# A change to a kernel

A Trainium2 kernel in raw Bass for eight cores. Each change is traced through the code before it is run; then its result is given, and at the end why.

## The inputs

From the reference program:

~~~python
D_MODEL = 1024
BATCH = 32
SEQ = 256
DEPTH = 2
DEC_BATCH = 4
DEC_SEQ = 2048
PAST_LEN = 256
GRID_W = 64
HEAD_DIM = 128
N_Q_HEADS = 4
N_KV_HEADS = 2
Q_PER_KV = N_Q_HEADS // N_KV_HEADS
ATTN_WIDTH = N_Q_HEADS * HEAD_DIM
KV_WIDTH = N_KV_HEADS * HEAD_DIM
WINDOW = 128
BLOCK = 128
ATTN_SCALE = HEAD_DIM ** -0.5
ROPE_BASE = 10000.0
NEG_INF = -1e30
RNN_WIDTH = 512
RNN_BLOCKS = 8
RNN_BLOCK_W = RNN_WIDTH // RNN_BLOCKS
CONV_W = 4
CONV_PAD_LEFT = 2
LRU_C = 8.0
AB_IN_WIDTH = ATTN_WIDTH + 2 * KV_WIDTH + 2 * RNN_WIDTH
AB_SPLITS = (ATTN_WIDTH, ATTN_WIDTH + KV_WIDTH, ATTN_WIDTH + 2 * KV_WIDTH, ATTN_WIDTH + 2 * KV_WIDTH + RNN_WIDTH)
AB_MIX_WIDTH = ATTN_WIDTH + RNN_WIDTH
CHUNK = 128
SGU_WIDTH = D_MODEL
SGU_GROUPS = 8
SGU_GROUP_W = SGU_WIDTH // SGU_GROUPS
N_EXPERTS = 16
EXPERT_FF = 2048
EC_FACTOR = 2
N_EVEN = (DEPTH + 1) // 2
N_ODD = DEPTH // 2
ALPHA = (2 * DEPTH) ** 0.25
BETA = (8 * DEPTH) ** -0.25
LN_EPS = 1e-6
def setup_inputs(seed: int = 0) -> dict:
    key = jax.random.key(seed)
    ks = iter(jax.random.split(key, 64))
    f32 = jnp.float32
    def nrm(shape, std):
        return jax.random.normal(next(ks), shape, f32) * std
    def gain(shape):
        return 1.0 + nrm(shape, 0.02)
    a_init = jax.random.uniform(next(ks), (N_EVEN, 2, RNN_WIDTH), f32, minval=0.9, maxval=0.999) ** (1.0 / LRU_C)
    return {
        "x_prompt": nrm((BATCH, SEQ, D_MODEL), 1.0),
        "x_sample": nrm((DEC_BATCH, DEC_SEQ, D_MODEL), 1.0),
        "cache_k": nrm((DEC_BATCH, N_EVEN, PAST_LEN, N_KV_HEADS, HEAD_DIM), 1.0),
        "cache_v": nrm((DEC_BATCH, N_EVEN, PAST_LEN, N_KV_HEADS, HEAD_DIM), 1.0),
        "state_rglru": nrm((DEC_BATCH, N_EVEN, 2, RNN_WIDTH), 0.5),
        "c": nrm((DEC_BATCH, D_MODEL), 1.0),
        "c_ctx": nrm((D_MODEL,), 1.0),
        "mod_w": nrm((DEPTH, D_MODEL, 6 * D_MODEL), 0.5 * D_MODEL ** -0.5),
        "mod_b": nrm((DEPTH, 6 * D_MODEL), 0.02),
        "ln_mix_g": gain((DEPTH, D_MODEL)),
        "ln_mix_b": nrm((DEPTH, D_MODEL), 0.02),
        "ln_ffn_g": gain((DEPTH, D_MODEL)),
        "ln_ffn_b": nrm((DEPTH, D_MODEL), 0.02),
        "ab_in_w": nrm((N_EVEN, D_MODEL, AB_IN_WIDTH), D_MODEL ** -0.5),
        "attn_sink": nrm((N_EVEN, N_Q_HEADS), 0.5),
        "rnn_conv_w": nrm((N_EVEN, CONV_W, RNN_WIDTH), CONV_W ** -0.5),
        "rnn_conv_b": nrm((N_EVEN, RNN_WIDTH), 0.02),
        "lru_wa": nrm((N_EVEN, 2, RNN_BLOCKS, RNN_BLOCK_W, RNN_BLOCK_W), RNN_BLOCK_W ** -0.5),
        "lru_ba": nrm((N_EVEN, 2, RNN_WIDTH), 0.05),
        "lru_wx": nrm((N_EVEN, 2, RNN_BLOCKS, RNN_BLOCK_W, RNN_BLOCK_W), RNN_BLOCK_W ** -0.5),
        "lru_bx": nrm((N_EVEN, 2, RNN_WIDTH), 0.05),
        "lru_lambda": jnp.log(a_init) - jnp.log1p(-a_init),
        "ab_out_w": nrm((N_EVEN, AB_MIX_WIDTH, D_MODEL), BETA * AB_MIX_WIDTH ** -0.5),
        "sgu_in_w": nrm((N_ODD, D_MODEL, 2 * SGU_WIDTH), D_MODEL ** -0.5),
        "sgu_in_b": nrm((N_ODD, 2 * SGU_WIDTH), 0.02),
        "sgu_ln_g": gain((N_ODD, SGU_WIDTH)),
        "sgu_ln_b": nrm((N_ODD, SGU_WIDTH), 0.02),
        "sgu_spatial_w": nrm((N_ODD, SGU_GROUPS, CHUNK, CHUNK), 0.5 * CHUNK ** -0.5),
        "sgu_spatial_b": 1.0 + nrm((N_ODD, SGU_GROUPS, CHUNK), 0.1),
        "sgu_out_w": nrm((N_ODD, SGU_WIDTH, D_MODEL), BETA * SGU_WIDTH ** -0.5),
        "router_w": nrm((DEPTH, D_MODEL, N_EXPERTS), D_MODEL ** -0.5),
        "moe_w1": nrm((DEPTH, N_EXPERTS, D_MODEL, EXPERT_FF), D_MODEL ** -0.5),
        "moe_w3": nrm((DEPTH, N_EXPERTS, D_MODEL, EXPERT_FF), D_MODEL ** -0.5),
        "moe_w2": nrm((DEPTH, N_EXPERTS, EXPERT_FF, D_MODEL), BETA * EXPERT_FF ** -0.5),
    }
~~~

## The kernel

This version passes the check below. Parts that the changes do not touch are left out, as marked.

~~~python
import numpy as np
from contextlib import ExitStack
import concourse.bass as bass
import concourse.mybir as mybir
from concourse.bass_utils import run_bass_kernel_spmd
F32 = mybir.dt.float32
BF16 = mybir.dt.bfloat16
U32 = mybir.dt.uint32
AF = mybir.ActivationFunctionType
ALU = mybir.AluOpType
AX = mybir.AxisListType
P = 128
T = 2048
D = 1024
NT = 16
KC = 8
NEGM = -30000.0
ALPHA = 4.0 ** 0.25
LN_EPS = 1e-6
ATTN_SCALE = 128.0 ** -0.5
NE = 16
GRP = 2
NIT = NT * 2
VR = {}
NV = 0
for _n, _k in ([('c', 8)] + [(f'modb{l}_{i}', 8) for l in range(2) for i in range(2)]
               + [('convw', 16), ('convb', 4), ('ba', 8), ('bx', 8), ('lam', 8), ('h0', 8), ('sgub_u', 8),
# ... lines 28 to 31 left out
RR = {}
# ... lines 33 to 39 left out
NR = len(RR)
class Region:
    def __init__(self, nc, base, size):
        self.nc, self.base, self.size, self.top = nc, base, size, 0
    def alloc(self, name, shape, dt):
        off = (self.top + 63) // 64 * 64
        n = int(np.prod(shape[1:]))
        nb = n * (2 if dt == BF16 else 4)
        assert off + nb <= self.size, f"{name}: {off + nb} > {self.size}"
        self.top = off + nb
        t = self.nc.alloc_sbuf_tensor_at(name, [shape[0], n], dt, offset=self.base + off)
        ap = t[:, :]
        if len(shape) == 3:
            ap = ap.rearrange("p (a b) -> p a b", b=shape[2])
        elif len(shape) == 4:
            ap = ap.rearrange("p (a b c) -> p a b c", b=shape[2], c=shape[3])
        return ap
    def sub(self, size):
        off = (self.top + 63) // 64 * 64
        assert off + size <= self.size
        self.top = off + size
        return Region(self.nc, self.base + off, size)
class Count:
    def __init__(self, sem):
        self.sem, self.n = sem, 0
    def up(self):
        self.n += 1
        return 1
class Piece:
    def __init__(self, src, shape, slot, nth):
        self.src, self.shape, self.slot, self.nth = src, shape, slot, nth
def build_program():
    nc = bass.Bass("TRN2", target_bir_lowering=False)
    def din(name, shape):
        return nc.dram_tensor(name, list(shape), F32, kind="ExternalInput").ap()
# ... lines 75 to 87 left out
    spwT_d = din("spwT", [128, 8 * 128])
    sgu_out_w = din("sgu_out_w", [D, D])
    router_w = din("router_w", [2, D, NE])
    moe_w1 = din("moe_w1", [2, NE, D, 2 * D])
    moe_w3 = din("moe_w3", [2, NE, D, 2 * D])
    moe_w2 = din("moe_w2", [2, NE, 2 * D, D])
    y_d = nc.dram_tensor("y", [T, D], F32, kind="ExternalOutput").ap()
    kv_d = nc.dram_tensor("kv_out", [T, 512], F32, kind="ExternalOutput").ap()
    st_d = nc.dram_tensor("st_out", [8, 1024], F32, kind="ExternalOutput").ap()
    es = ExitStack()
    with es:
        base = (int(nc.sbuf_base) + 63) // 64 * 64
        A = Region(nc, base, int(nc.sbuf_usable_end) - base)
        ps = [es.enter_context(nc.psum_tensor(f"ps{i}", [P, 512], F32))[:, :] for i in range(8)]
        def sem(name):
            return es.enter_context(nc.semaphore(name))
        identf = A.alloc('identf', [P, 128], F32)
        identb = A.alloc('identb', [P, 128], BF16)
# ... lines 106 to 122 left out
        p2r = A.sub(32768)
        hT = Region(nc, p2r.base, p2r.size).alloc('hT', [P, 8, T], BF16)
        xm_tok = Region(nc, p2r.base, p2r.size).alloc('xm_tok', [P, NT, D], BF16)
# ... lines 126 to 130 left out
        def over(region):
            return Region(nc, region.base + (region.top + 63) // 64 * 64, region.size - (region.top + 63) // 64 * 64)
        def vcol(name, j=0, n=1):
            b = VR[name][0] + j
            return Vc[:, b:b + n]
        carry, ctxb = (vcol('flags', j) for j in range(2))
        kcap, slot0 = vcol('route', 0), vcol('route', 1)
        def wslot(p):
            ap = slots[p.slot][:, 0:p.shape[1] * p.shape[2]]
            return ap.rearrange("p (a b) -> p a b", b=p.shape[2])
        pieces = {}
        held = [0] * 6
        def piece(tag, W2d, c0, ncols, slot):
            kc = W2d.shape[0] // 128
            src = W2d.rearrange("(kc p) n -> p kc n", p=128)[:, :, c0:c0 + ncols]
            pieces[tag] = Piece(src, [P, kc, ncols], slot, held[slot])
            held[slot] += 1
        def moe_pieces(l, ring):
            j = 0
            for e_ in range(NE):
                for fg in range(4):
                    for nm in ('w1', 'w3', 'w2'):
                        s = ring[j % 6]
                        if nm == 'w2':
                            src = moe_w2[l, e_, fg * 512:(fg + 1) * 512, :].rearrange("(fc p) d -> p fc d", p=128)
                            pieces[f'{nm}_{l}_{e_}_{fg}'] = Piece(src, [P, 4, D], s, held[s])
                            held[s] += 1
                        else:
                            W = moe_w1 if nm == 'w1' else moe_w3
                            piece(f'{nm}_{l}_{e_}_{fg}', W[l, e_], fg * 512, 512, s)
                        j += 1
        for i in range(2):
            for h in range(2):
# ... lines 164 to 196 left out
        w_used = [sem(f'w_used{s}') for s in range(6)]
        def wfull(p):
            return w_full[p.slot], 16 * (p.nth + 1)
        def wused(p):
            return w_used[p.slot], p.nth + 1
        def issue(e, last):
            while True:
                tag = order[issued[0]]
                p = pieces[tag]
                if p.nth > 0:
                    e.wait_ge(w_used[p.slot], p.nth)
                e.dma_start(out=wslot(p), in_=p.src).then_inc(w_full[p.slot], 16)
                issued[0] += 1
                if tag == last:
                    return
# ... lines 212 to 214 left out
        def meet(e, name):
            nstage[name] += 1
            e.drain().then_inc(stage_end, 1)
            e.wait_ge(stage_end, 5 * nstage[name])
# ... lines 219 to 227 left out
        def pe_cols(e, l):
            for i in range(2):
                for h in range(2):
                    p = pieces[f'modc{l}_{i}_{h}']
                    w = wslot(p)
                    e.wait_ge(*wfull(p))
                    for oc in range(4):
                        col = i * 8 + h * 4 + oc
                        for kc in range(KC):
                            mm = e.matmul(ps[0][:, col:col + 1], w[:, kc, oc * 128:(oc + 1) * 128], sc[:, kc:kc + 1],
                                          start=kc == 0, stop=kc == KC - 1)
                    mm.then_inc(w_used[p.slot], 1)
        def dve_cols(e, dv, l):
            for i in range(2):
                e.wait_ge(*wused(pieces[f'modc{l}_{i}_1']))
                e.wait_ge(*wused(pieces[f'modc{l}_1_1']))
                e.tensor_tensor(out=modc[:, l, 8 * i:8 * i + 8], in0=ps[0][:, 8 * i:8 * i + 8], in1=vcol(f'modb{l}_{i}', 0, 8),
                                op=ALU.add).then_inc(dv.sem, dv.up())
            e.wait_ge(dv.sem, dv.n)
            e.tensor_scalar(out=modc[:, l, 8:16], in0=modc[:, l, 8:16], scalar1=1.0, scalar2=None,
                            op0=ALU.add).then_inc(cols_ok, 1)
        def sp_row(e, name, key, dst):
            nrow[key] += 1
            e.dma_start(out=dst, in_=rowsrc[RR[name]:RR[name] + 1, :].partition_broadcast(P)).then_inc(row_ld[key], 16)
        def pe_row(e, l, i):
            at = rows_at[f'{l}_{i}']
            for h in range(2):
                p = pieces[f'modr{l}_{i}_{h}']
                w = wslot(p)
                e.wait_ge(*wfull(p))
                if at > 0:
                    e.wait_ge(row_add, at + h - 1)
                for kc in range(KC):
                    mm = e.matmul(ps[1 + h], scB[:, kc, :], w[:, kc, :], start=kc == 0, stop=kc == KC - 1)
                mm.then_inc(w_used[p.slot], 1)
        def dve_row(e, dv, l, i, dst, key, nth, plus1=False):
            e.wait_ge(row_ld[key], 16 * nth)
            for h in range(2):
                e.wait_ge(*wused(pieces[f'modr{l}_{i}_{h}']))
                e.tensor_tensor(out=dst[:, h * 512:(h + 1) * 512], in0=dst[:, h * 512:(h + 1) * 512], in1=ps[1 + h],
                                op=ALU.add).then_inc(row_add, 1)
            if plus1:
                e.wait_ge(row_add, rows_at[f'{l}_{i}'] + 2)
                e.tensor_scalar(out=dst, in0=dst, scalar1=1.0, scalar2=None, op0=ALU.add).then_inc(dv.sem, dv.up())
# ... lines 272 to 324 left out
        ln_var, ln_std, ln_nrm, ln_xn, ln_g, ln_b = (sem(f'ln_{k}') for k in ('var', 'std', 'nrm', 'xn', 'g', 'b'))
        class LN:
            def __init__(self, nth, nth_b=0):
                self.at, self.at_b = NT * nth, NT * nth_b
# ... lines 329 to 341 left out
        def act_ln(e, L, tc, st, xn, src):
            s = st[:, 16 * (tc % 2):16 * (tc % 2) + 16]
            e.wait_ge(ln_var, L.at + tc + 1)
            e.activation(out=s[:, 14:15], in_=s[:, 13:14], func=AF.Sqrt, bias=LN_EPS, scale=1.0).then_inc(ln_std, 1)
            e.wait_ge(ln_nrm, L.at + tc + 1)
            if tc >= 2:
                e.wait_ge(ln_b, L.at_b + tc - 1)
            e.activation(out=xn, in_=src, func=AF.Identity, bias=s[:, 15:16], scale=s[:, 14:15]).then_inc(ln_xn, 1)
        ep = {}
        for l in range(2):
            ep[l] = {k: sem(f'ep{l}_{k}') for k in ('mm', 'gm', 'sum')}
# ... lines 353 to 385 left out
        def pool_epilogue(e, gp, l, rows):
            L = ep[l]['ln']
            for tc in range(NT):
                xn = xnb[tc % 2]
                e.wait_ge(ln_g, L.at + tc + 1)
                e.tensor_tensor(out=xres[:, tc, :], in0=xn, in1=rows['lnb'], op=ALU.add).then_inc(gp.sem, gp.up())
                e.wait_ge(gp.sem, gp.n)
                e.tensor_tensor(out=xn, in0=xres[:, tc, :], in1=rows['s4p'], op=ALU.mult).then_inc(gp.sem, gp.up())
                e.wait_ge(gp.sem, gp.n)
                e.tensor_tensor(out=xm_tok[:, tc, :], in0=xn, in1=rows['s3'], op=ALU.add).then_inc(ln_b, 1)
        m_r = Region(nc, P4.base, P4.size)
        g5 = m_r.alloc('g5', [P, D], F32)
        flng = m_r.alloc('ffn_lng', [P, D], F32)
        flnb = m_r.alloc('ffn_lnb', [P, D], F32)
        gT = m_r.alloc('gT', [P, 2, NE], F32)
        idxT = m_r.alloc('idxT', [P, 2, NE], F32)
        pos = m_r.alloc('pos', [P, 2, 128], F32)
        tokv = m_r.alloc('tokv', [P, 2, 128, 5], BF16)
        rt_r, ex_r, fl_r = over(m_r), over(m_r), over(m_r)
        xmT = [rt_r.alloc(f'xmT{i}', [P, 8, 128], BF16) for i in range(2)]
# ... lines 406 to 417 left out
        yg = [ex_r.alloc(f'yg{i}', [P, GRP, 2, D], BF16) for i in range(2)]
        sel = ex_r.alloc('sel', [P, NT, 256], BF16)
        xgT = [ex_r.alloc(f'xgT{i}', [P, 8, 256], BF16) for i in range(2)]
        hid = [ex_r.alloc(f'hid{i}', [P, 4, 256], BF16) for i in range(2)]
        s1 = [ex_r.alloc(f'silu{i}', [P, 256], F32) for i in range(2)]
        selT = [ex_r.alloc(f'selT{i}', [P, GRP * 2, 128], BF16) for i in range(2)]
        fst = fl_r.alloc('ffn_st', [P, 32], F32)
        fxn = [fl_r.alloc(f'ffn_xn{i}', [P, D], F32) for i in range(2)]
        per = {'tr': NT, 'xt': NT, 'lg': NT, 'sub': 1, 'exp': 1, 'affn': 2, 'atr': 2, 'cnt': 45, 'tot': 15, 'tie': 2, 'toff': 1, 'tkn': 1,
               'soff': 1, 'slot': 1, 'str': 1, 'split': 6, 'gi': NE, 'gie': 2 * NE, 'selb': NT * NE, 'gat': KC * NE, 'gev': KC * NE,
               'hmm': 16 * NE, 'silu': 16 * NE, 'hid': 16 * NE, 'stb': NT * NE // GRP, 'smm': 2 * NT * NE // GRP,
               'sadd': 2 * NT * NE // GRP, 'ymm': 3 * NE, 'yev': 4 * NE}
        msem = {k: sem(f'moe_{k}') for k in per}
        ffn_ln = [LN(1, 1), LN(4, 3)]
        def moe_at(l):
            return lambda k, n: (msem[k], l * per[k] + n)
        def psb(i):
            return ps[i].bitcast(BF16)
        NB = NT // (GRP * 4)
        NCONST = 6 + 45
        def pe_prog(e):
            e.wait_ge(vec_ld, 16)
# ... lines 440 to 593 left out
            def sgu_a(tc):
                for half in range(2):
                    if tc == 0:
                        e.wait_ge(*wfull(wv[half]))
                        e.wait_ge(u_ev, 31 + half - 2)
                    else:
                        e.wait_ge(sv_add, 2 * tc - 1 + half)
                    for kc in range(KC):
                        mm = e.matmul(ps[half], hT[:, kc, tc * 128:(tc + 1) * 128], wslot(wv[half])[:, kc, :], start=kc == 0, stop=kc == KC - 1)
                    mm.then_inc(sv_mm, 1)
# ... lines 604 to 629 left out
        def pe_moe(e, l):
# ... lines 631 to 656 left out
            e.matmul(ps[6][:, 16:17], grp_before, fewb[:, 2:3], start=True, stop=True).then_inc(msem['soff'], 1)
            e.wait_ge(*q('slot', 1))
            for h in range(2):
                mm = e.transpose(ps[3][:, 256 + h * 128:256 + (h + 1) * 128], place[:, h * 128:(h + 1) * 128], identf)
            mm.then_inc(msem['str'], 1)
            meet(e, 'pe')
            free = {6: q('str', 1), 7: q('str', 1)}
            nsc = [0]
            def scatter(grp, tc):
                i = nsc[0]
                nsc[0] += 1
                e.wait_ge(*q('stb', i + 1))
                for dh in range(2):
                    e.wait_ge(*free[6 + dh])
                    if tc == 0:
                        e.wait_ge(*q('yev', 4 * GRP * (grp + 1)))
                    for k in range(GRP * 2):
                        mm = e.matmul(ps[6 + dh], selT[tc % 2][:, k, :], yg[grp % 2][:, k // 2, k % 2, dh * 512:(dh + 1) * 512],
                                      start=k == 0, stop=k == GRP * 2 - 1)
                    mm.then_inc(msem['smm'], 1)
                    free[6 + dh] = q('sadd', 2 * i + dh + 1)
            def slot_values(e_):
                e.wait_ge(*free[7])
                for jc in range(2):
                    for tc in range(NT):
                        if jc == 0:
                            e.wait_ge(*q('selb', NT * e_ + tc + 1))
                        mm = e.matmul(ps[7][:, jc * 8:jc * 8 + 5], sel[:, tc, jc * 128:(jc + 1) * 128],
                                      tokv[:, tc % 2, (tc // 2) * NE + e_, :], start=tc == 0, stop=tc == NT - 1)
                mm.then_inc(msem['gi'], 1)
                free[7] = q('gie', 2 * (e_ + 1))
            def gather(e_):
                for dc in range(KC):
                    b = 6 + dc % 2
                    e.wait_ge(*free[b])
                    for tc in range(NT):
                        mm = e.matmul(ps[b][:, 0:256], xm_tok[:, tc, dc * 128:(dc + 1) * 128], sel[:, tc, :], start=tc == 0, stop=tc == NT - 1)
                    mm.then_inc(msem['gat'], 1)
                    free[b] = q('gev', KC * e_ + dc + 1)
            e.wait_ge(*q('split', 6))
            slot_values(0)
            gather(0)
            for e_ in range(NE):
                grp = e_ // GRP
                for fg in range(4):
                    p1, p3, p2 = (pieces[f'{nm}_{l}_{e_}_{fg}'] for nm in ('w1', 'w3', 'w2'))
                    slot = (e_ % GRP) * 4 + fg
                    e.wait_ge(*wfull(p1))
                    if fg == 0:
                        e.wait_ge(*q('gev', KC * (e_ + 1)))
                    for fc in range(4):
                        i = (4 * e_ + fg) * 4 + fc
                        b = 4 + fc % 2
                        if i >= 2:
                            e.wait_ge(*q('hid', i - 1))
                        for dc in range(KC):
                            mm = e.matmul(ps[b][:, 0:256], wslot(p1)[:, dc, fc * 128:(fc + 1) * 128], xgT[e_ % 2][:, dc, :],
# ... lines 714 to 718 left out
                        for dc in range(KC):
                            mm = e.matmul(ps[b][:, 256:512], wslot(p3)[:, dc, fc * 128:(fc + 1) * 128], xgT[e_ % 2][:, dc, :],
                                          start=dc == 0, stop=dc == KC - 1)
                        mm.then_inc(msem['hmm'], 1)
                    e.wait_ge(*wfull(p2))
                    for jc in range(2):
                        if grp >= 1:
                            scatter(grp - 1, slot * NB + jc)
                        if jc == 0:
                            e.wait_ge(*q('hid', 4 * (4 * e_ + fg + 1)))
                            if fg == 0 and e_ > 0:
                                e.wait_ge(*q('yev', 4 * e_))
                        for dh in range(2):
                            for fc in range(4):
                                mm = e.matmul(ps[jc * 2 + dh], hid[fg % 2][:, fc, jc * 128:(jc + 1) * 128],
                                              wslot(p2)[:, fc, dh * 512:(dh + 1) * 512],
                                              start=fg == 0 and fc == 0, stop=fg == 3 and fc == 3)
                            if fg == 3 and not (jc == 1 and dh == 1):
                                mm.then_inc(msem['ymm'], 1)
                    mm.then_inc(w_used[p2.slot], 1)
                    e.drain().then_inc(w_used[p3.slot], 1)
                    if e_ + 1 < NE and fg == 2:
                        slot_values(e_ + 1)
                        gather(e_ + 1)
            for tc in range(NT):
                scatter(NE // GRP - 1, tc)
            meet(e, 'pe')
            meet(e, 'pe')
        def act_prog(e):
            ac = Count(sa)
            e.wait_ge(vec_ok, 1)
            e.activation(out=sc, in_=vcol('c', 0, 8), func=AF.Silu).then_inc(sc_ok, 1)
            e.activation(out=esink, in_=vcol('sink', 0, 4), func=AF.Exp).then_inc(ac.sem, ac.up())
            e.activation(out=nsp, in_=vcol('lam', 0, 8), func=AF.Exp, scale=-1.0).then_inc(ac.sem, ac.up())
# ... lines 753 to 755 left out
            def evict_hT(l):
                e.wait_ge(cols_ok, l + 1)
                for g4 in range(4):
                    for kc in range(KC):
                        i = 32 * l + g4 * KC + kc
                        e.wait_ge(h_tr, i + 1)
                        e.activation(out=hT[:, kc, g4 * 512:(g4 + 1) * 512], in_=ps[i % 4], func=AF.Identity,
                                     bias=modc[:, l, kc:kc + 1], scale=modc[:, l, 8 + kc:9 + kc]).then_inc(h_ev, 1)
# ... lines 764 to 837 left out
        def act_moe(e, l):
            q = moe_at(l)
            e.wait_ge(*q('sub', 1))
            e.activation(out=lgs, in_=lgs, func=AF.Exp).then_inc(msem['exp'], 1)
            meet(e, 'act')
            def evict_xg(e_):
                for dc in range(KC):
                    e.wait_ge(*q('gat', KC * e_ + dc + 1))
                    e.activation(out=xgT[e_ % 2][:, dc, :], in_=ps[6 + dc % 2][:, 0:256], func=AF.Copy).then_inc(msem['gev'], 1)
            evict_xg(0)
            for e_ in range(NE):
                for fg in range(4):
                    for fc in range(4):
                        e.wait_ge(*q('hmm', (4 * e_ + fg) * 4 + fc + 1))
                        e.activation(out=s1[fc % 2], in_=ps[4 + fc % 2][:, 0:256], func=AF.Silu).then_inc(msem['silu'], 1)
                    if e_ + 1 < NE and fg == 2:
                        evict_xg(e_ + 1)
# ... lines 855 to 902 left out
            def normed(itn):
                n, kv, i2 = itn // 2, itn % 2, itn % 2
                bo = 3 if i2 == 0 else 7
                e.wait_ge(att_o, itn + 1)
                for g in range(2):
                    e.tensor_scalar(out=rden[i2][:, g * 128:(g + 1) * 128], in0=ps[bo][:, 256 + g * 128:256 + (g + 1) * 128],
                                    scalar1=esink[:, 2 * kv + g:2 * kv + g + 1], scalar2=None, op0=ALU.add).then_inc(dv.sem, dv.up())
                e.wait_ge(dv.sem, dv.n)
                e.reciprocal(out=rden[i2], in_=rden[i2]).then_inc(dv.sem, dv.up())
                e.wait_ge(dv.sem, dv.n)
                e.tensor_tensor(out=attT[:, 2 * kv:2 * kv + 2, n * 128:(n + 1) * 128], in0=ps[bo][:, 0:256].rearrange("p (a b) -> p a b", b=128),
                                in1=rden[i2].rearrange("p (a b) -> p a b", b=128), op=ALU.mult).then_inc(att_n, 1)
# ... lines 915 to 1011 left out
        def dve_moe(e, dv, l):
            q = moe_at(l)
            def step(ins):
                ins.then_inc(dv.sem, dv.up())
                e.wait_ge(dv.sem, dv.n)
# ... lines 1017 to 1059 left out
            step(e.tensor_tensor_scan(out=place, data0=ones256, data1=taken, initial=slot0, op0=ALU.mult, op1=ALU.add))
            e.wait_ge(*q('soff', 1))
            e.scalar_tensor_tensor(out=place, in0=place, scalar=ps[6][:, 16:17], in1=taken, op0=ALU.add, op1=ALU.mult).then_inc(msem['slot'], 1)
            e.wait_ge(*q('str', 1))
            step(e.tensor_copy(out=pos, in_=ps[3][:, 256:512].rearrange("p (h c) -> p h c", h=2)))
            meet(e, 'dve')
            nb = [0]
            def selT_build(grp, tc):
                i = nb[0]
                nb[0] += 1
                if i >= 2:
                    e.wait_ge(*q('smm', 2 * i - 2))
                if tc == 0:
                    e.wait_ge(*q('gie', 2 * GRP * (grp + 1)))
                for k in range(GRP * 2):
                    ins = e.tensor_scalar(out=selT[tc % 2][:, k, :], in0=iota128, scalar1=float(128 * tc),
                                          scalar2=idxT[:, k % 2, grp * GRP + k // 2:grp * GRP + k // 2 + 1], op0=ALU.add, op1=ALU.is_equal)
                ins.then_inc(msem['stb'], 1)
            def scatter_add(grp, tc):
                i = grp * NT + tc
                for dh in range(2):
                    xs = xres[:, tc, dh * 512:(dh + 1) * 512]
                    e.wait_ge(*q('smm', 2 * i + dh + 1))
                    e.scalar_tensor_tensor(out=xs, in0=xs, scalar=ALPHA if grp == 0 else 1.0, in1=ps[6 + dh], op0=ALU.mult,
                                           op1=ALU.add).then_inc(msem['sadd'], 1)
            def sel_build(e_):
                for tc in range(NT):
                    c = (tc // 2) * NE + e_
                    e.tensor_scalar(out=sel[:, tc, :], in0=iota256, scalar1=pos[:, tc % 2, c:c + 1], scalar2=None,
                                    op0=ALU.is_equal).then_inc(msem['selb'], 1)
            def slot_values(e_):
                e.wait_ge(*q('gi', e_ + 1))
                v = ps[7][:, 0:16].rearrange("p (j c) -> p j c", c=8)
                e.tensor_reduce(out=gT[:, :, e_], in_=v[:, :, 0:3], axis=AX.X, op=ALU.add).then_inc(msem['gie'], 1)
                e.tensor_reduce(out=idxT[:, :, e_], in_=v[:, :, 3:5], axis=AX.X, op=ALU.add).then_inc(msem['gie'], 1)
            sel_build(0)
            slot_values(0)
            for e_ in range(NE):
                grp = e_ // GRP
                for fg in range(4):
                    slot = (e_ % GRP) * 4 + fg
                    if grp >= 1:
                        for i2 in range(NB):
                            selT_build(grp - 1, slot * NB + i2)
                    for fc in range(4):
                        e.wait_ge(*q('silu', (4 * e_ + fg) * 4 + fc + 1))
                        e.tensor_tensor(out=hid[fg % 2][:, fc, :], in0=s1[fc % 2], in1=ps[4 + fc % 2][:, 256:512], op=ALU.mult).then_inc(msem['hid'], 1)
                    for jc in range(2):
                        if grp >= 1:
                            scatter_add(grp - 1, slot * NB + jc)
                    if e_ + 1 < NE and fg == 1:
                        sel_build(e_ + 1)
                    if e_ + 1 < NE and fg == 2:
                        slot_values(e_ + 1)
                e.wait_ge(*q('ymm', 3 * (e_ + 1)))
                for jc in range(2):
                    for dh in range(2):
                        if jc == 1 and dh == 1:
                            e.wait_ge(*wused(pieces[f'w2_{l}_{e_}_3']))
                        e.scalar_tensor_tensor(out=yg[grp % 2][:, e_ % GRP, jc, dh * 512:(dh + 1) * 512], in0=ps[jc * 2 + dh],
                                               scalar=gT[:, jc, e_:e_ + 1], in1=g5[:, dh * 512:(dh + 1) * 512], op0=ALU.mult,
                                               op1=ALU.mult).then_inc(msem['yev'], 1)
            for tc in range(NT):
                selT_build(NE // GRP - 1, tc)
                if tc >= 1:
                    scatter_add(NE // GRP - 1, tc - 1)
            scatter_add(NE // GRP - 1, NT - 1)
            meet(e, 'dve')
            e.wait_ge(row_ld['fg'], 16 * (l + 1))
            for tc in range(NT):
                dve_ln(e, dv, ffn_ln[l], tc, fst, fxn[tc % 2], flng)
# ... lines 1131 to 1202 left out
        def pool_moe(e, gp, l):
# ... lines 1204 to 1207 left out
            e.iota(tokv[:, :, :, 3], [[0, 256]], base=0, channel_multiplier=1, allow_small_or_imprecise_dtypes=True).then_inc(msem['split'], 1)
            for h in range(2):
                e.iota(tokv[:, h, :, 4].rearrange("p (s e) -> p s e", e=NE), [[256, 8], [0, NE]], base=128 * h, channel_multiplier=0,
                       allow_small_or_imprecise_dtypes=True).then_inc(msem['split'], 1)
# ... lines 1212 to 1214 left out
            e.tensor_copy(out=tokv[:, :, :, 0], in_=af).then_inc(msem['split'], 1)
            e.wait_ge(*q('split', 4))
            e.tensor_tensor(out=rest, in0=af, in1=tokv[:, :, :, 0], op=ALU.subtract).then_inc(gp.sem, gp.up())
            e.wait_ge(gp.sem, gp.n)
            e.tensor_copy(out=tokv[:, :, :, 1], in_=rest).then_inc(msem['split'], 1)
            e.wait_ge(*q('split', 5))
            e.tensor_tensor(out=rest, in0=rest, in1=tokv[:, :, :, 1], op=ALU.subtract).then_inc(gp.sem, gp.up())
            e.wait_ge(gp.sem, gp.n)
            e.tensor_copy(out=tokv[:, :, :, 2], in_=rest).then_inc(msem['split'], 1)
            meet(e, 'pool')
            issue(e, order[last])
            if l == 0:
                issue(e, 'modc1_1_1')
            meet(e, 'pool')
            e.wait_ge(row_ld['fb'], 16 * (l + 1))
            L = ffn_ln[l]
# ... lines 1231 to 1234 left out
        def sp_prog(e):
# ... lines 1236 to 1261 left out
                e.dma_start(out=xres[:, tc, :], in_=x_in[tc * 128:(tc + 1) * 128, :]).then_inc(xres_ld[tc % 4], 16)
                if tc + 4 < NT:
                    e.wait_ge(xres_ld[tc % 4], 16 * (tc // 4 + 1))
            meet(e, 'sp')
            sp_moe(e, 0)
            for nm, key, dst in (('sgub_v', 'g2', vb), ('sgu_ln_g', 'lng', lg), ('sgu_ln_b', 'lnb', lb), ('spb', 's4p', spb)):
                sp_row(e, nm, key, dst)
            meet(e, 'sp')
            for nm, key in (('modb1_2', 'g2'), ('modb1_3', 's3'), ('modb1_4', 's4p'), ('ln_mix_g1', 'lng'), ('ln_mix_b1', 'lnb')):
                sp_row(e, nm, key, rows1[key])
            meet(e, 'sp')
            sp_moe(e, 1)
        def sp_moe(e, l):
            q = moe_at(l)
            for nm, key, dst in ((f'modb{l}_5', 'g5', g5), (f'ln_ffn_g{l}', 'fg', flng), (f'ln_ffn_b{l}', 'fb', flnb)):
                sp_row(e, nm, key, dst)
            meet(e, 'sp')
            meet(e, 'sp')
            if l == 1:
                for tc in range(NT):
                    e.wait_ge(ln_b, ffn_ln[l].at_b + tc + 1)
                    e.dma_start(out=y_d[tc * 128:(tc + 1) * 128, :], in_=xres[:, tc, :]).then_inc(y_out, 16)
                e.wait_ge(y_out, 16 * NT)
            meet(e, 'sp')
# ... lines 1286 to 1308 left out
def _prep_shared(inp):
    f = lambda k: np.ascontiguousarray(np.asarray(inp[k], dtype=np.float32))
    sh = {}
# ... lines 1312 to 1321 left out
        for gi, wsrc in enumerate((wa, wx)):
# ... lines 1323 to 1327 left out
    sh["spwT"] = np.ascontiguousarray(f("sgu_spatial_w")[0].transpose(2, 0, 1).reshape(128, 1024))
    sh["sgu_out_w"] = f("sgu_out_w")[0]
    sh["router_w"] = f("router_w")
    sh["moe_w1"] = f("moe_w1")
    sh["moe_w3"] = f("moe_w3")
    sh["moe_w2"] = f("moe_w2")
    return sh
def _rope_tables():
    t = np.arange(T)
    row = (t // 64).astype(np.float32)
    col = (t % 64).astype(np.float32)
    nf = 32
    freqs = (np.float32(10000.0) ** (-np.arange(nf, dtype=np.float32) / np.float32(nf))).astype(np.float32)
    ang = np.concatenate([row[:, None] * freqs, col[:, None] * freqs], axis=-1).astype(np.float32)
    cos, sin = np.cos(ang), np.sin(ang)
    dd = np.arange(128)
    C = cos[:, dd // 2].T
    Ss = sin[:, dd // 2].T * np.where(dd % 2 == 0, -1.0, 1.0)[:, None]
    return np.ascontiguousarray(np.concatenate([C, Ss], axis=1).astype(np.float32))
def _masks(is_sample):
    m = np.zeros((128, 16, 2, 128), np.float32)
    kk = np.arange(128)[:, None]
    qq = np.arange(128)[None, :]
    for n in range(16):
        if is_sample:
            m[:, n, 0, :] = np.where(kk >= qq, 0.0, NEGM) if n >= 1 else NEGM
            m[:, n, 1, :] = np.where(kk <= qq, 0.0, NEGM) if n <= 14 else NEGM
        else:
            m[:, n, 0, :] = 0.0 if n % 2 == 1 else NEGM
            m[:, n, 1, :] = 0.0 if n % 2 == 0 else NEGM
    return np.ascontiguousarray(m.reshape(128, -1))
def _prep_core(inp, core):
# ... lines 1360 to 1368 left out
    V = np.zeros((NV, 128), np.float32)
    def put(name, arr):
        b, n = VR[name]
        V[b:b + n] = np.asarray(arr, np.float32).reshape(n, 128)
# ... lines 1373 to 1417 left out
_CACHE = {}
def kernel(**inputs):
    if 'nc' not in _CACHE:
        _CACHE['nc'] = build_program()
    sh = _prep_shared(inputs)
# ... lines 1423 to 1428 left out
    R = res.results
# ... lines 1430 to 1437 left out
~~~

## The check

Each version is built for the chip and then run in the instruction-level simulator with its race detector on. The run must end, and the outputs must be finite and agree with the reference within bounds. A version can fail by a data race, a semaphore race, a deadlock, NaN or inf, wrong values, a read of memory that it has not written, or a refusal by the build. The simulator fills memory that was never written with NaN and refuses most reads of bytes that still belong to an earlier tile.

## Change 1, to the kernel above

~~~diff
--- before.py
+++ after.py
@@ -21,6 +21,15 @@
 NE = 16
 GRP = 2
 NIT = NT * 2
+NGRP = NE // GRP + 1
+def members(g):
+    return (2 * g, 2 * g + 1) if g < NGRP - 2 else (NE - 2 + g - (NGRP - 2),)
+def put_back(e_, fg):
+    if e_ < 2:
+        return []
+    if e_ < NE - 2:
+        return [(e_ // 2 - 1, (e_ % 2) * 8 + fg * 2 + i) for i in range(2)]
+    return [(NGRP - 3 + e_ - (NE - 2), fg * 4 + i) for i in range(4)]
 VR = {}
 NV = 0
 for _n, _k in ([('c', 8)] + [(f'modb{l}_{i}', 8) for l in range(2) for i in range(2)]
@@ -88,9 +97,10 @@
     spwT_d = din("spwT", [128, 8 * 128])
     sgu_out_w = din("sgu_out_w", [D, D])
     router_w = din("router_w", [2, D, NE])
-    moe_w1 = din("moe_w1", [2, NE, D, 2 * D])
-    moe_w3 = din("moe_w3", [2, NE, D, 2 * D])
-    moe_w2 = din("moe_w2", [2, NE, 2 * D, D])
+    moe_w1 = din("moe_w1", [2, NE, 4, 128, 4096])
+    moe_w3 = din("moe_w3", [2, NE, 4, 128, 4096])
+    moe_w2 = din("moe_w2", [2, NE, 4, 128, 4096])
+    xm_d = nc.dram_tensor("xm_rows", [T, D], BF16).ap()
     y_d = nc.dram_tensor("y", [T, D], F32, kind="ExternalOutput").ap()
     kv_d = nc.dram_tensor("kv_out", [T, 512], F32, kind="ExternalOutput").ap()
     st_d = nc.dram_tensor("st_out", [8, 1024], F32, kind="ExternalOutput").ap()
@@ -151,13 +161,11 @@
                 for fg in range(4):
                     for nm in ('w1', 'w3', 'w2'):
                         s = ring[j % 6]
-                        if nm == 'w2':
-                            src = moe_w2[l, e_, fg * 512:(fg + 1) * 512, :].rearrange("(fc p) d -> p fc d", p=128)
-                            pieces[f'{nm}_{l}_{e_}_{fg}'] = Piece(src, [P, 4, D], s, held[s])
-                            held[s] += 1
-                        else:
-                            W = moe_w1 if nm == 'w1' else moe_w3
-                            piece(f'{nm}_{l}_{e_}_{fg}', W[l, e_], fg * 512, 512, s)
+                        W = {'w1': moe_w1, 'w3': moe_w3, 'w2': moe_w2}[nm]
+                        shape = [P, 4, D] if nm == 'w2' else [P, KC, 512]
+                        src = W[l, e_, fg].rearrange("p (a b) -> p a b", b=shape[2])
+                        pieces[f'{nm}_{l}_{e_}_{fg}'] = Piece(src, shape, s, held[s])
+                        held[s] += 1
                         j += 1
         for i in range(2):
             for h in range(2):
@@ -399,6 +407,7 @@
         flnb = m_r.alloc('ffn_lnb', [P, D], F32)
         gT = m_r.alloc('gT', [P, 2, NE], F32)
         idxT = m_r.alloc('idxT', [P, 2, NE], F32)
+        idxI = m_r.alloc('idxI', [P, 2, NE], U32)
         pos = m_r.alloc('pos', [P, 2, 128], F32)
         tokv = m_r.alloc('tokv', [P, 2, 128, 5], BF16)
         rt_r, ex_r, fl_r = over(m_r), over(m_r), over(m_r)
@@ -418,22 +427,24 @@
         yg = [ex_r.alloc(f'yg{i}', [P, GRP, 2, D], BF16) for i in range(2)]
         sel = ex_r.alloc('sel', [P, NT, 256], BF16)
         xgT = [ex_r.alloc(f'xgT{i}', [P, 8, 256], BF16) for i in range(2)]
+        xg_r = Region(nc, p2r.base, p2r.size)
+        xg = [xg_r.alloc(f'xg{i}', [P, 2, D], BF16) for i in range(2)]
         hid = [ex_r.alloc(f'hid{i}', [P, 4, 256], BF16) for i in range(2)]
         s1 = [ex_r.alloc(f'silu{i}', [P, 256], F32) for i in range(2)]
         selT = [ex_r.alloc(f'selT{i}', [P, GRP * 2, 128], BF16) for i in range(2)]
         fst = fl_r.alloc('ffn_st', [P, 32], F32)
         fxn = [fl_r.alloc(f'ffn_xn{i}', [P, D], F32) for i in range(2)]
         per = {'tr': NT, 'xt': NT, 'lg': NT, 'sub': 1, 'exp': 1, 'affn': 2, 'atr': 2, 'cnt': 45, 'tot': 15, 'tie': 2, 'toff': 1, 'tkn': 1,
-               'soff': 1, 'slot': 1, 'str': 1, 'split': 6, 'gi': NE, 'gie': 2 * NE, 'selb': NT * NE, 'gat': KC * NE, 'gev': KC * NE,
-               'hmm': 16 * NE, 'silu': 16 * NE, 'hid': 16 * NE, 'stb': NT * NE // GRP, 'smm': 2 * NT * NE // GRP,
-               'sadd': 2 * NT * NE // GRP, 'ymm': 3 * NE, 'yev': 4 * NE}
+               'soff': 1, 'slot': 1, 'str': 1, 'split': 6, 'gi': NE, 'gie': 3 * NE, 'selb': NT * NE, 'gat': 2 * NE, 'gev': 2 * NE,
+               'hmm': 16 * NE, 'silu': 16 * NE, 'hid': 16 * NE, 'stb': NT * NGRP, 'smm': 2 * NT * NGRP,
+               'sadd': 2 * NT * NGRP, 'ymm': 3 * NE, 'yev': 4 * NE}
         msem = {k: sem(f'moe_{k}') for k in per}
+        xm_st, xg_ld = sem('xm_st'), sem('xg_ld')
         ffn_ln = [LN(1, 1), LN(4, 3)]
         def moe_at(l):
             return lambda k, n: (msem[k], l * per[k] + n)
         def psb(i):
             return ps[i].bitcast(BF16)
-        NB = NT // (GRP * 4)
         NCONST = 6 + 45
         def pe_prog(e):
             e.wait_ge(vec_ld, 16)
@@ -661,18 +672,17 @@
             mm.then_inc(msem['str'], 1)
             meet(e, 'pe')
             free = {6: q('str', 1), 7: q('str', 1)}
-            nsc = [0]
-            def scatter(grp, tc):
-                i = nsc[0]
-                nsc[0] += 1
+            def scatter(g, tc):
+                i = g * NT + tc
+                mem = members(g)
                 e.wait_ge(*q('stb', i + 1))
                 for dh in range(2):
                     e.wait_ge(*free[6 + dh])
                     if tc == 0:
-                        e.wait_ge(*q('yev', 4 * GRP * (grp + 1)))
-                    for k in range(GRP * 2):
-                        mm = e.matmul(ps[6 + dh], selT[tc % 2][:, k, :], yg[grp % 2][:, k // 2, k % 2, dh * 512:(dh + 1) * 512],
-                                      start=k == 0, stop=k == GRP * 2 - 1)
+                        e.wait_ge(*q('yev', 4 * (mem[-1] + 1)))
+                    for k in range(2 * len(mem)):
+                        mm = e.matmul(ps[6 + dh], selT[tc % 2][:, k, :], yg[mem[0] // 2 % 2][:, mem[k // 2] % 2, k % 2, dh * 512:(dh + 1) * 512],
+                                      start=k == 0, stop=k == 2 * len(mem) - 1)
                     mm.then_inc(msem['smm'], 1)
                     free[6 + dh] = q('sadd', 2 * i + dh + 1)
             def slot_values(e_):
@@ -684,26 +694,28 @@
                         mm = e.matmul(ps[7][:, jc * 8:jc * 8 + 5], sel[:, tc, jc * 128:(jc + 1) * 128],
                                       tokv[:, tc % 2, (tc // 2) * NE + e_, :], start=tc == 0, stop=tc == NT - 1)
                 mm.then_inc(msem['gi'], 1)
-                free[7] = q('gie', 2 * (e_ + 1))
-            def gather(e_):
-                for dc in range(KC):
-                    b = 6 + dc % 2
+                free[7] = q('gie', 3 * (e_ + 1))
+            def turn(e_):
+                e.wait_ge(xg_ld, 32 * (l * NE + e_ + 1))
+                for b in (6, 7):
                     e.wait_ge(*free[b])
-                    for tc in range(NT):
-                        mm = e.matmul(ps[b][:, 0:256], xm_tok[:, tc, dc * 128:(dc + 1) * 128], sel[:, tc, :], start=tc == 0, stop=tc == NT - 1)
+                    for dc in range(4):
+                        for jc in range(2):
+                            c0 = (4 * (b - 6) + dc) * 128
+                            mm = e.transpose(psb(b)[:, dc * 256 + jc * 128:dc * 256 + (jc + 1) * 128], xg[e_ % 2][:, jc, c0:c0 + 128], identb)
                     mm.then_inc(msem['gat'], 1)
-                    free[b] = q('gev', KC * e_ + dc + 1)
+                    free[b] = q('gev', 2 * e_ + b - 5)
             e.wait_ge(*q('split', 6))
             slot_values(0)
-            gather(0)
+            slot_values(1)
+            turn(0)
             for e_ in range(NE):
-                grp = e_ // GRP
                 for fg in range(4):
                     p1, p3, p2 = (pieces[f'{nm}_{l}_{e_}_{fg}'] for nm in ('w1', 'w3', 'w2'))
-                    slot = (e_ % GRP) * 4 + fg
+                    todo = put_back(e_, fg)
                     e.wait_ge(*wfull(p1))
                     if fg == 0:
-                        e.wait_ge(*q('gev', KC * (e_ + 1)))
+                        e.wait_ge(*q('gev', 2 * (e_ + 1)))
                     for fc in range(4):
                         i = (4 * e_ + fg) * 4 + fc
                         b = 4 + fc % 2
@@ -722,26 +734,29 @@
                         mm.then_inc(msem['hmm'], 1)
                     e.wait_ge(*wfull(p2))
                     for jc in range(2):
-                        if grp >= 1:
-                            scatter(grp - 1, slot * NB + jc)
+                        for g, tc in todo[jc * len(todo) // 2:(jc + 1) * len(todo) // 2]:
+                            scatter(g, tc)
                         if jc == 0:
                             e.wait_ge(*q('hid', 4 * (4 * e_ + fg + 1)))
                             if fg == 0 and e_ > 0:
                                 e.wait_ge(*q('yev', 4 * e_))
                         for dh in range(2):
                             for fc in range(4):
+                                first = jc == 0 and dh == 0 and fc == 0
                                 mm = e.matmul(ps[jc * 2 + dh], hid[fg % 2][:, fc, jc * 128:(jc + 1) * 128],
                                               wslot(p2)[:, fc, dh * 512:(dh + 1) * 512],
                                               start=fg == 0 and fc == 0, stop=fg == 3 and fc == 3)
+                                if first:
+                                    mm.then_inc(w_used[p3.slot], 1)
                             if fg == 3 and not (jc == 1 and dh == 1):
                                 mm.then_inc(msem['ymm'], 1)
                     mm.then_inc(w_used[p2.slot], 1)
-                    e.drain().then_inc(w_used[p3.slot], 1)
+                    if e_ + 2 < NE and fg == 1:
+                        slot_values(e_ + 2)
                     if e_ + 1 < NE and fg == 2:
-                        slot_values(e_ + 1)
-                        gather(e_ + 1)
-            for tc in range(NT):
-                scatter(NE // GRP - 1, tc)
+                        turn(e_ + 1)
+            for tc in range(NT):
+                scatter(NGRP - 1, tc)
             meet(e, 'pe')
             meet(e, 'pe')
         def act_prog(e):
@@ -841,9 +856,10 @@
             e.activation(out=lgs, in_=lgs, func=AF.Exp).then_inc(msem['exp'], 1)
             meet(e, 'act')
             def evict_xg(e_):
-                for dc in range(KC):
-                    e.wait_ge(*q('gat', KC * e_ + dc + 1))
-                    e.activation(out=xgT[e_ % 2][:, dc, :], in_=ps[6 + dc % 2][:, 0:256], func=AF.Copy).then_inc(msem['gev'], 1)
+                for b in (6, 7):
+                    e.wait_ge(*q('gat', 2 * e_ + b - 5))
+                    e.activation(out=xgT[e_ % 2][:, 4 * (b - 6):4 * (b - 5), :], in_=psb(b).rearrange("p (a b) -> p a b", b=256),
+                                 func=AF.Copy).then_inc(msem['gev'], 1)
             evict_xg(0)
             for e_ in range(NE):
                 for fg in range(4):
@@ -1063,26 +1079,27 @@
             e.wait_ge(*q('str', 1))
             step(e.tensor_copy(out=pos, in_=ps[3][:, 256:512].rearrange("p (h c) -> p h c", h=2)))
             meet(e, 'dve')
-            nb = [0]
-            def selT_build(grp, tc):
-                i = nb[0]
-                nb[0] += 1
+            def selT_build(g, tc):
+                i = g * NT + tc
+                mem = members(g)
                 if i >= 2:
                     e.wait_ge(*q('smm', 2 * i - 2))
                 if tc == 0:
-                    e.wait_ge(*q('gie', 2 * GRP * (grp + 1)))
-                for k in range(GRP * 2):
+                    e.wait_ge(*q('gie', 3 * (mem[-1] + 1)))
+                for k in range(2 * len(mem)):
                     ins = e.tensor_scalar(out=selT[tc % 2][:, k, :], in0=iota128, scalar1=float(128 * tc),
-                                          scalar2=idxT[:, k % 2, grp * GRP + k // 2:grp * GRP + k // 2 + 1], op0=ALU.add, op1=ALU.is_equal)
+                                          scalar2=idxT[:, k % 2, mem[k // 2]:mem[k // 2] + 1], op0=ALU.add, op1=ALU.is_equal)
                 ins.then_inc(msem['stb'], 1)
-            def scatter_add(grp, tc):
-                i = grp * NT + tc
+            def scatter_add(g, tc):
+                i = g * NT + tc
                 for dh in range(2):
                     xs = xres[:, tc, dh * 512:(dh + 1) * 512]
                     e.wait_ge(*q('smm', 2 * i + dh + 1))
-                    e.scalar_tensor_tensor(out=xs, in0=xs, scalar=ALPHA if grp == 0 else 1.0, in1=ps[6 + dh], op0=ALU.mult,
+                    e.scalar_tensor_tensor(out=xs, in0=xs, scalar=ALPHA if g == 0 else 1.0, in1=ps[6 + dh], op0=ALU.mult,
                                            op1=ALU.add).then_inc(msem['sadd'], 1)
             def sel_build(e_):
+                if e_ > 0:
+                    e.wait_ge(*q('gi', e_))
                 for tc in range(NT):
                     c = (tc // 2) * NE + e_
                     e.tensor_scalar(out=sel[:, tc, :], in0=iota256, scalar1=pos[:, tc % 2, c:c + 1], scalar2=None,
@@ -1091,39 +1108,40 @@
                 e.wait_ge(*q('gi', e_ + 1))
                 v = ps[7][:, 0:16].rearrange("p (j c) -> p j c", c=8)
                 e.tensor_reduce(out=gT[:, :, e_], in_=v[:, :, 0:3], axis=AX.X, op=ALU.add).then_inc(msem['gie'], 1)
+                e.tensor_tensor(out=idxI[:, :, e_], in0=v[:, :, 3], in1=v[:, :, 4], op=ALU.add).then_inc(msem['gie'], 1)
                 e.tensor_reduce(out=idxT[:, :, e_], in_=v[:, :, 3:5], axis=AX.X, op=ALU.add).then_inc(msem['gie'], 1)
-            sel_build(0)
-            slot_values(0)
+            for e_ in range(2):
+                sel_build(e_)
+                slot_values(e_)
             for e_ in range(NE):
-                grp = e_ // GRP
                 for fg in range(4):
-                    slot = (e_ % GRP) * 4 + fg
-                    if grp >= 1:
-                        for i2 in range(NB):
-                            selT_build(grp - 1, slot * NB + i2)
+                    todo = put_back(e_, fg)
+                    for g, tc in todo[0:2]:
+                        selT_build(g, tc)
                     for fc in range(4):
                         e.wait_ge(*q('silu', (4 * e_ + fg) * 4 + fc + 1))
                         e.tensor_tensor(out=hid[fg % 2][:, fc, :], in0=s1[fc % 2], in1=ps[4 + fc % 2][:, 256:512], op=ALU.mult).then_inc(msem['hid'], 1)
-                    for jc in range(2):
-                        if grp >= 1:
-                            scatter_add(grp - 1, slot * NB + jc)
-                    if e_ + 1 < NE and fg == 1:
-                        sel_build(e_ + 1)
-                    if e_ + 1 < NE and fg == 2:
-                        slot_values(e_ + 1)
+                    for i, (g, tc) in enumerate(todo):
+                        scatter_add(g, tc)
+                        if i + 2 < len(todo):
+                            selT_build(*todo[i + 2])
+                    if e_ + 2 < NE and fg == 0:
+                        sel_build(e_ + 2)
+                    if e_ + 2 < NE and fg == 1:
+                        slot_values(e_ + 2)
                 e.wait_ge(*q('ymm', 3 * (e_ + 1)))
                 for jc in range(2):
                     for dh in range(2):
                         if jc == 1 and dh == 1:
                             e.wait_ge(*wused(pieces[f'w2_{l}_{e_}_3']))
-                        e.scalar_tensor_tensor(out=yg[grp % 2][:, e_ % GRP, jc, dh * 512:(dh + 1) * 512], in0=ps[jc * 2 + dh],
+                        e.scalar_tensor_tensor(out=yg[e_ // 2 % 2][:, e_ % 2, jc, dh * 512:(dh + 1) * 512], in0=ps[jc * 2 + dh],
                                                scalar=gT[:, jc, e_:e_ + 1], in1=g5[:, dh * 512:(dh + 1) * 512], op0=ALU.mult,
                                                op1=ALU.mult).then_inc(msem['yev'], 1)
             for tc in range(NT):
-                selT_build(NE // GRP - 1, tc)
+                selT_build(NGRP - 1, tc)
                 if tc >= 1:
-                    scatter_add(NE // GRP - 1, tc - 1)
-            scatter_add(NE // GRP - 1, NT - 1)
+                    scatter_add(NGRP - 1, tc - 1)
+            scatter_add(NGRP - 1, NT - 1)
             meet(e, 'dve')
             e.wait_ge(row_ld['fg'], 16 * (l + 1))
             for tc in range(NT):
@@ -1222,6 +1240,19 @@
             e.wait_ge(gp.sem, gp.n)
             e.tensor_copy(out=tokv[:, :, :, 2], in_=rest).then_inc(msem['split'], 1)
             meet(e, 'pool')
+            def fetch(e_):
+                e.wait_ge(*q('gie', 3 * (e_ + 1)))
+                if e_ >= 2:
+                    e.wait_ge(*q('gat', 2 * (e_ - 1)))
+                for jc in range(2):
+                    e.indirect_dma_start(out=xg[e_ % 2][:, jc, :], out_offset=None, in_=xm_d[:, :],
+                                         in_offset=bass.IndirectOffsetOnAxis(idxI[:, jc, e_:e_ + 1], 0)).then_inc(xg_ld, 16)
+            e.wait_ge(xm_st, 16 * NT * (l + 1))
+            fetch(0)
+            fetch(1)
+            for e_ in range(2, NE):
+                issue(e, f'w1_{l}_{e_ - 1}_0')
+                fetch(e_)
             issue(e, order[last])
             if l == 0:
                 issue(e, 'modc1_1_1')
@@ -1262,6 +1293,7 @@
                 e.dma_start(out=xres[:, tc, :], in_=x_in[tc * 128:(tc + 1) * 128, :]).then_inc(xres_ld[tc % 4], 16)
                 if tc + 4 < NT:
                     e.wait_ge(xres_ld[tc % 4], 16 * (tc // 4 + 1))
+            sp_store_xm(e, 0)
             meet(e, 'sp')
             sp_moe(e, 0)
             for nm, key, dst in (('sgub_v', 'g2', vb), ('sgu_ln_g', 'lng', lg), ('sgu_ln_b', 'lnb', lb), ('spb', 's4p', spb)):
@@ -1269,8 +1301,13 @@
             meet(e, 'sp')
             for nm, key in (('modb1_2', 'g2'), ('modb1_3', 's3'), ('modb1_4', 's4p'), ('ln_mix_g1', 'lng'), ('ln_mix_b1', 'lnb')):
                 sp_row(e, nm, key, rows1[key])
+            sp_store_xm(e, 1)
             meet(e, 'sp')
             sp_moe(e, 1)
+        def sp_store_xm(e, l):
+            for tc in range(NT):
+                e.wait_ge(ln_b, ep[l]['ln'].at_b + tc + 1)
+                e.dma_start(out=xm_d[tc * 128:(tc + 1) * 128, :], in_=xm_tok[:, tc, :]).then_inc(xm_st, 16)
         def sp_moe(e, l):
             q = moe_at(l)
             for nm, key, dst in ((f'modb{l}_5', 'g5', g5), (f'ln_ffn_g{l}', 'fg', flng), (f'ln_ffn_b{l}', 'fb', flnb)):
@@ -1328,9 +1365,11 @@
     sh["spwT"] = np.ascontiguousarray(f("sgu_spatial_w")[0].transpose(2, 0, 1).reshape(128, 1024))
     sh["sgu_out_w"] = f("sgu_out_w")[0]
     sh["router_w"] = f("router_w")
-    sh["moe_w1"] = f("moe_w1")
-    sh["moe_w3"] = f("moe_w3")
-    sh["moe_w2"] = f("moe_w2")
+    for k_ in ("moe_w1", "moe_w3"):
+        w_ = f(k_).reshape(2, NE, KC, 128, 4, 512)
+        sh[k_] = np.ascontiguousarray(w_.transpose(0, 1, 4, 3, 2, 5)).reshape(2, NE, 4, 128, 4096)
+    w_ = f("moe_w2").reshape(2, NE, 4, 4, 128, D)
+    sh["moe_w2"] = np.ascontiguousarray(w_.transpose(0, 1, 2, 4, 3, 5)).reshape(2, NE, 4, 128, 4096)
     return sh
 def _rope_tables():
     t = np.arange(T)
~~~

### Trace

1. The diff, hunk by hunk.
 - `NGRP`, `members`, `put_back`: the scatter schedule, 9 groups instead of 8.
 - `moe_w1/w3/w2` become `[2, NE, 4, 128, 4096]`; `xm_d` is a DRAM scratch of [2048, 1024] BF16.
 - `moe_pieces`: sources from the new layout.
 - `idxI`: U32 tile of [128, 2, 16]. `xg`: two tiles at `p2r.base`.
 - `per`: `gie` is 3 per expert, `gat` and `gev` 2, and `stb`, `smm`, `sadd` follow `NGRP`. New semaphores `xm_st`, `xg_ld`.
 - PE: `scatter` by group; `turn` replaces `gather` (banks 6, 7); the drain becomes an increment on the first down-projection matmul; `slot_values` runs two experts ahead.
 - ACT: `evict_xg` in two wide copies.
 - DVE: `selT_build`, `scatter_add`, `sel_build`, a third instruction in `slot_values`, the new schedule, `yg` indices.
 - Pool: `fetch`, with indirect DMAs. SP: `sp_store_xm`. Host: weights transposed.

2. Schedule helpers. `members(0)` = (0,1), `members(6)` = (12,13), `members(7)` = (14,), `members(8)` = (15,). `put_back(2,0)` gives (0,0),(0,1); `put_back(3,3)` gives (0,14),(0,15). `put_back(14,fg)` gives four chunks of group 6, and `put_back(15,fg)` four of group 7. Group 8 runs after the loop. Hence `i = g*16+tc` rises by one in order, and the `stb` total 144 is 16*9.

3. Weights. Host w1: reshape (2,16,8,128,4,512), transpose to (l,e,fg,p,kc,n); the device splits 4096 as (8,512). w2: (l,e,fg,fc,p,d) becomes (l,e,fg,p,fc,d), split as (4,1024). Both equal the old pieces, so the layout is sound.

4. Release of w3. The first matmul of the down projection carries `mm.then_inc(w_used[p3.slot], 1)`, after every `p3` matmul in program order. The Trainium skill's TensorE page says matmuls start and complete in program order, so this closes. The final `w_used[p2.slot]` increment sits on the fc=3 matmul, a different instruction.

5. `yg` reuse. Expert 4 writes `yg[0]` after DVE has done `scatter_add` of group 0 in experts 2 and 3. Expert 14 writes `yg[1][:,0]`; group 5 was put back during 12 and 13. Expert 15 writes `yg[1][:,1]`, while group 7 reads index 0. No overlap arises.

6. Could DVE and PE block each other? First trip: `sel_build(0)`, `slot_values(0)` waits `gi` 1; PE produces it; `sel_build(1)` waits `gi` 1, PE then waits `free[7]` = `gie` 3, and DVE reaches `gie` 6. Middle, e_=4: DVE at fg 0 builds `sel` for 6 after `gi` 6, which PE reached at (3, fg 1). PE's `slot_values(6)` at (4, fg 1) waits bank 7's last `sadd`, which DVE issues earlier in the same fg. At e_=14 DVE builds chunks 0 and 1, makes `hid`, then alternates add and build; PE scatters 0 and 1, runs half the down projection, then scatters 2 and 3. Each wait points backward.

7. Could Pool stall the weights? `fetch(2)` follows `issue(e, 'w1_l_1_0')`. That piece needs the slot of w1 at (0, fg 2) released. PE reaches that with weights already issued; `turn(1)` at (0, fg 2) needs `fetch(1)`, already issued. `fetch(2)` needs `gie` 9, reached at (0, fg 1), and `gat` 2 from `turn(0)`. `fetch(15)` has the same distances. No cycle appears.

8. `turn`. `psb(b)` is 1024 BF16 columns; dc 3, jc 1 ends at 3*256+256 = 1024, one bank. Input and identity are BF16, as is the output. ACT reads the bank as (4,256) into `xgT[..., 4*(b-6):4*(b-5), :]`, right for both banks. Overwrites of `xgT[e_%2]` follow the earlier expert's matmuls in PE order before `gat`. Bank 6 and 7 handover uses `gev` 2e+1 and 2e+2, matching `free[b]`.

9. `xg` lies over `xm_tok` rows 0 to 3: 2 × 4096 bytes = 8192. Who still reads those? SP's stores: `fetch` waits `xm_st` 16*16*(l+1), the total of every store issued so far, so it means all have landed. The router's reads precede the `meet`. Layer 1's later writes of that region follow further meets.

10. `xg_ld`. Pool runs `fetch(0)` then `fetch(1)`. Each issues two DMAs with `.then_inc(xg_ld, 16)`. `fetch(1)` waits only `gie` 6, and for e_ < 2 no `gat`. So four DMAs, 64 increments, can be in flight. PE runs `e.wait_ge(xg_ld, 32 * (l * NE + e_ + 1))`, that is 32, for `turn(0)`. Must those 32 come from `fetch(0)`? Nothing waits for `fetch(0)` before `fetch(1)` is issued: `gie` 6 comes from `slot_values(1)`, which PE executes before `turn(0)`.

11. The Trainium skill's DMA page says that two DMAs in flight sharing a semaphore let a wait pass early, because the later one fills the count, and that no order holds across the 16 engines. Partial counts of `fetch(1)` plus partial counts of `fetch(0)` can therefore make 32 while part of `xg[0]` is not landed. Later trips repeat it: `fetch(2)` waits `gat` 2, from `turn(0)`, which says nothing of `fetch(1)`; so the wait at 64 for `turn(1)` can be met by `fetch(2)`. Contrast `xres_ld[tc % 4]` and `w_full[p.slot]`, where each reuse follows a wait. The suspicion stands.

12. `idxI`. `e.tensor_tensor(out=idxI[:, :, e_], in0=v[:, :, 3], in1=v[:, :, 4], op=ALU.add)` has `v = ps[7][...]`, so both tensor inputs lie in PSUM. The Trainium skill's PSUM page says that VectorE takes at most one tensor input from PSUM, and reads the second as zeros with no error. Then `idxI` keeps only column 3, the token's partition number 0..127, and loses the 128*h + 256*s part from column 4. The fetched rows would be wrong, though in bounds. Whether the builder refuses this or the simulator models it is not shown.

13. Remaining places. Indices for empty slots sum to 0, which is in bounds. `fetch` waits `gie` 3*(e_+1), after both index writes. `selT_build` waits the same count for `idxT`. `idxI` adds 128 bytes per partition; the total cannot be formed from the printed lines. The middles of `pe_moe`, `dve_moe` and `pool_moe` are left out.

14. Weighing. Two faults were found. The shared `xg_ld` leaves a wait that different increments can meet, from the first expert on, and the race detector judges it by ordering regardless of the values. The two PSUM inputs of `idxI` give wrong rows on the chip, or a refusal if the builder checks it; either is less certain in the simulator. The forecast is a semaphore race at the `xg_ld` wait of `turn(0)`.

Verdict before the run: it fails with a semaphore race (chance of passing: 12 in 100).

### Result

The version was refused by the build.

~~~text
AssertionError: tensor_tensor: in0 and in1 cannot both be in PSUM; an instruction reads at most one non-scalar input from PSUM (copy one to SBUF first)
  line 1342, in build_program: block.vector(dve_prog)
  line 981, in dve_prog: dve_moe(e, dv, 0)
  line 1115, in dve_moe: slot_values(e_)
  line 1111, in slot_values: e.tensor_tensor(out=idxI[:, :, e_], in0=v[:, :, 3], in1=v[:, :, 4], op=ALU.add).then_inc(msem['gie'], 1)
~~~

## Trying a fix

Step 12 found this fault: `in0` and `in1` of the `idxI` add in `slot_values` are columns 3 and 4 of `ps[7]`. The repair copies `idxT`, already their sum in SBUF. It also separates `xg_ld` by buffer, the hazard of steps 10 and 11.

~~~diff
--- before.py
+++ after.py
@@ -440,5 +440,5 @@
                'sadd': 2 * NT * NGRP, 'ymm': 3 * NE, 'yev': 4 * NE}
         msem = {k: sem(f'moe_{k}') for k in per}
-        xm_st, xg_ld = sem('xm_st'), sem('xg_ld')
+        xm_st, xg_ld = sem('xm_st'), [sem(f'xg_ld{i}') for i in range(2)]
         ffn_ln = [LN(1, 1), LN(4, 3)]
         def moe_at(l):
@@ -697,5 +697,5 @@
                 free[7] = q('gie', 3 * (e_ + 1))
             def turn(e_):
-                e.wait_ge(xg_ld, 32 * (l * NE + e_ + 1))
+                e.wait_ge(xg_ld[e_ % 2], 32 * (l * NE // 2 + e_ // 2 + 1))
                 for b in (6, 7):
                     e.wait_ge(*free[b])
@@ -1109,6 +1109,7 @@
                 v = ps[7][:, 0:16].rearrange("p (j c) -> p j c", c=8)
                 e.tensor_reduce(out=gT[:, :, e_], in_=v[:, :, 0:3], axis=AX.X, op=ALU.add).then_inc(msem['gie'], 1)
-                e.tensor_tensor(out=idxI[:, :, e_], in0=v[:, :, 3], in1=v[:, :, 4], op=ALU.add).then_inc(msem['gie'], 1)
                 e.tensor_reduce(out=idxT[:, :, e_], in_=v[:, :, 3:5], axis=AX.X, op=ALU.add).then_inc(msem['gie'], 1)
+                e.wait_ge(*q('gie', 3 * e_ + 2))
+                e.tensor_copy(out=idxI[:, :, e_], in_=idxT[:, :, e_]).then_inc(msem['gie'], 1)
             for e_ in range(2):
                 sel_build(e_)
@@ -1247,5 +1248,5 @@
                 for jc in range(2):
                     e.indirect_dma_start(out=xg[e_ % 2][:, jc, :], out_offset=None, in_=xm_d[:, :],
-                                         in_offset=bass.IndirectOffsetOnAxis(idxI[:, jc, e_:e_ + 1], 0)).then_inc(xg_ld, 16)
+                                         in_offset=bass.IndirectOffsetOnAxis(idxI[:, jc, e_:e_ + 1], 0)).then_inc(xg_ld[e_ % 2], 16)
             e.wait_ge(xm_st, 16 * NT * (l + 1))
             fetch(0)
~~~

The copy has one SBUF input and waits `gie` 3*e_+2, so `idxT` is written; `gie` still rises by three per expert. Each `xg_ld` gains 32 per fetch, and for e_ >= 2 `fetch(e_)` waits the `gat` of the turn that waited for its buffer's previous load (between the layers the meets stand), so no increment runs ahead. One more semaphore is needed. The Pool and SP programs may hold a fault that the refusal hid, chiefly in the indirect DMA or a left-out line. A pass is likelier than not. Chance of passing: 75 in 100.

The patched version passed the check.

The run confirms that the refusal is gone and that nothing else fails; the patched version was not run on a chip. The patch cures the fault, and the change is kept whole. `free[7]` still waits `gie` 3 * (e_ + 1), which now includes a copy that does not read bank 7; the two reductions' count, 3 * e_ + 2, would do. The `xg_ld` split was not tested alone, so its need is not proven by a run.

## Why change 1 failed

The rule that decides the case is that a VectorE instruction takes at most one non-scalar input from PSUM; the Trainium skill's PSUM page states it, and the build enforces it. Before the change, `slot_values` formed the index by `e.tensor_reduce(out=idxT[:, :, e_], in_=v[:, :, 3:5], ...)`, which has a single PSUM input and needed no second one.

On a chip. The build refuses this version, so no program exists and nothing reaches a chip.

The trace in hindsight. Step 12 reached the line and the limit, then left it at "Whether the builder refuses this or the simulator models it is not shown". Step 14 called it "less certain" and ranked the `xg_ld` wait first. That ranking is the error. Both operands are printed as slices of `ps[7]`, so the breach holds for every call on every schedule. The check also lists "a refusal by the build", and each version is built before it is run. A semaphore race can only be reported by a simulation that starts.

The fault of steps 10 and 11 was never run by itself. By the printed code it is likely real: nothing orders the increments of `fetch(1)` after the wait for 32 in `turn(0)`, or after the increments of `fetch(0)`. In the patched version `turn` waits on `xg_ld[e_ % 2]`. Within a layer, the next fetch of the same parity waits for the `gat` of the earlier turn.

To carry over. When a change adds a two-input VectorE instruction, trace each tensor input through its views to the memory it lives in; two from PSUM break a stated limit, and such a certain operand fault is met at the build, ahead of any race that needs a run.
